# Rescheduling of the side transposes (q, k and head outputs) within each head's four steps of the attention loop, with matching changes to the order on ScalarE, VectorE and TensorE and to the first output-projection filler

A Trainium2 kernel in raw Bass, reviewed for correctness before it was run.

## The reference

~~~python
import math
import jax, jax.numpy as jnp
from jax import lax
import numpy as np
D_MODEL = 1024
BATCH = 1
SEQ = 512
DEPTH = 2
N_MIXERS = 2
QK_DIM = 64
V_DIM = 2 * QK_DIM
N_HEADS = D_MODEL // V_DIM
ROPE_DIM = QK_DIM // 4
ROPE_THETA = 500000.0
Q_BLOCK = 128
POOL_WINDOWS = (2, 4, 8, 16)
N_POOL_GROUPS = len(POOL_WINDOWS)
POOL_GROUP = D_MODEL // N_POOL_GROUPS
D_FF = 4 * D_MODEL
EPS = 1e-6
LAMBDA_STD = 0.1
kernel_name = "hybrid_diffattn_multiscale_pool_encoder"
def rmsnorm(x, g):
    xf = x.astype(jnp.float32)
    y = xf * lax.rsqrt(jnp.mean(xf * xf, axis=-1, keepdims=True) + EPS) * g.astype(jnp.float32)
    return y.astype(x.dtype)
def lambda_init_fn(layer_idx):
    return 0.8 - 0.6 * math.exp(-0.3 * layer_idx)
def rope_tables(positions):
    inv_freq = ROPE_THETA ** (-jnp.arange(0, ROPE_DIM, 2, dtype=jnp.float32) / ROPE_DIM)
    ang = positions.astype(jnp.float32)[..., None] * inv_freq
    return jnp.cos(ang)[:, None], jnp.sin(ang)[:, None]
def partial_rope(x, cos, sin):
    half = ROPE_DIM // 2
    xf = x.astype(jnp.float32)
    x1, x2, xp = xf[..., :half], xf[..., half:ROPE_DIM], xf[..., ROPE_DIM:]
    rot = jnp.concatenate([x1 * cos - x2 * sin, x2 * cos + x1 * sin, xp], axis=-1)
    return rot.astype(x.dtype)
def diff_attention(h, cos, sin, w_qkv, w_o, q_gain, k_gain, lam_q1, lam_k1, lam_q2, lam_k2,
                   sub_gain, lambda_init):
    B, S, D = h.shape
    qkv = h @ w_qkv
    q, k, v = qkv[..., :D], qkv[..., D:2 * D], qkv[..., 2 * D:]
    q = q.reshape(B, S, N_HEADS, 2, QK_DIM).transpose(3, 0, 2, 1, 4)
    k = k.reshape(B, S, N_HEADS, 2, QK_DIM).transpose(3, 0, 2, 1, 4)
    v = v.reshape(B, S, N_HEADS, V_DIM).transpose(0, 2, 1, 3)
    q = partial_rope(rmsnorm(q, q_gain), cos, sin)
    k = partial_rope(rmsnorm(k, k_gain), cos, sin)
    scale = 1.0 / math.sqrt(QK_DIM)
    lam = (jnp.exp(jnp.sum(lam_q1.astype(jnp.float32) * lam_k1.astype(jnp.float32)))
           - jnp.exp(jnp.sum(lam_q2.astype(jnp.float32) * lam_k2.astype(jnp.float32)))
           + lambda_init)
    n_blk = S // Q_BLOCK
    qb = q.reshape(2, B, N_HEADS, n_blk, Q_BLOCK, QK_DIM).transpose(3, 0, 1, 2, 4, 5)
    def attend_block(q_blk):
        s = jnp.einsum('mbhqd,mbhkd->mbhqk', q_blk, k).astype(jnp.float32) * scale
        p = jax.nn.softmax(s, axis=-1)
        a = p[0] - lam * p[1]
        return jnp.einsum('bhqk,bhkv->bhqv', a.astype(v.dtype), v)
    o = lax.map(attend_block, qb)
    o = o.transpose(1, 2, 0, 3, 4).reshape(B, N_HEADS, S, V_DIM)
    o = rmsnorm(o, sub_gain) * (1.0 - lambda_init)
    o = o.transpose(0, 2, 1, 3).reshape(B, S, N_HEADS * V_DIM)
    return o @ w_o
def multiscale_pool(h, w_group, ch_scale):
    B, S, D = h.shape
    hf = h.astype(jnp.float32)
    cs = jnp.concatenate([jnp.zeros((B, 1, D), jnp.float32), jnp.cumsum(hf, axis=1)], axis=1)
    t = jnp.arange(S)
    pooled = []
    for g, w in enumerate(POOL_WINDOWS):
        lo = jnp.clip(t - w // 2, 0, S)
        hi = jnp.clip(t + w // 2, 0, S)
        csg = cs[..., g * POOL_GROUP:(g + 1) * POOL_GROUP]
        tot = jnp.take(csg, hi, axis=1) - jnp.take(csg, lo, axis=1)
        cnt = (hi - lo).astype(jnp.float32)[None, :, None]
        pooled.append(tot / cnt)
    mean = jnp.concatenate(pooled, axis=-1)
    diff = (mean - hf).astype(h.dtype).reshape(B, S, N_POOL_GROUPS, POOL_GROUP)
    y = jnp.einsum('bsgc,gcd->bsgd', diff, w_group).reshape(B, S, D)
    return y * ch_scale
def sqrelu_mlp(h, w1, w2):
    return jnp.square(jax.nn.relu(h @ w1)) @ w2
def setup_inputs(seed: int = 0) -> dict:
    key = jax.random.key(seed)
    ks = jax.random.split(key, 20)
    n_attn = (DEPTH + N_MIXERS - 1) // N_MIXERS
    n_pool = DEPTH // N_MIXERS
    f32 = jnp.float32
    nrm = lambda k, shape, s: jax.random.normal(k, shape, f32) * s
    x = jax.random.normal(ks[0], (BATCH, SEQ, D_MODEL), f32)
    offsets = jax.random.randint(ks[1], (BATCH, 1), 0, 4096, dtype=jnp.int32)
    positions = (offsets + jnp.arange(SEQ, dtype=jnp.int32)[None, :]).astype(jnp.int32)
    return {
        "x": x,
        "positions": positions,
        "norm_mix": 1.0 + nrm(ks[2], (DEPTH, D_MODEL), 0.05),
        "norm_mlp": 1.0 + nrm(ks[3], (DEPTH, D_MODEL), 0.05),
        "attn_w_qkv": nrm(ks[4], (n_attn, D_MODEL, 3 * D_MODEL), D_MODEL ** -0.5),
        "attn_w_o": nrm(ks[5], (n_attn, N_HEADS * V_DIM, D_MODEL), (N_HEADS * V_DIM) ** -0.5),
        "attn_q_gain": 1.0 + nrm(ks[6], (n_attn, QK_DIM), 0.05),
        "attn_k_gain": 1.0 + nrm(ks[7], (n_attn, QK_DIM), 0.05),
        "attn_lam_q1": nrm(ks[8], (n_attn, QK_DIM), LAMBDA_STD),
        "attn_lam_k1": nrm(ks[9], (n_attn, QK_DIM), LAMBDA_STD),
        "attn_lam_q2": nrm(ks[10], (n_attn, QK_DIM), LAMBDA_STD),
        "attn_lam_k2": nrm(ks[11], (n_attn, QK_DIM), LAMBDA_STD),
        "attn_sub_gain": 1.0 + nrm(ks[12], (n_attn, V_DIM), 0.05),
        "pool_w": nrm(ks[13], (n_pool, N_POOL_GROUPS, POOL_GROUP, POOL_GROUP), POOL_GROUP ** -0.5),
        "pool_scale": 0.5 + nrm(ks[14], (n_pool, D_MODEL), 0.05),
        "mlp_w1": nrm(ks[15], (DEPTH, D_MODEL, D_FF), D_MODEL ** -0.5),
        "mlp_w2": nrm(ks[16], (DEPTH, D_FF, D_MODEL), D_FF ** -0.5),
    }
def reference(x, positions, norm_mix, norm_mlp, attn_w_qkv, attn_w_o, attn_q_gain, attn_k_gain,
              attn_lam_q1, attn_lam_k1, attn_lam_q2, attn_lam_k2, attn_sub_gain,
              pool_w, pool_scale, mlp_w1, mlp_w2):
    cos, sin = rope_tables(positions)
    for i in range(DEPTH):
        j = i // N_MIXERS
        h = rmsnorm(x, norm_mix[i])
        if i % N_MIXERS == 0:
            y = diff_attention(h, cos, sin, attn_w_qkv[j], attn_w_o[j], attn_q_gain[j], attn_k_gain[j],
                               attn_lam_q1[j], attn_lam_k1[j], attn_lam_q2[j], attn_lam_k2[j],
                               attn_sub_gain[j], lambda_init_fn(i))
        else:
            y = multiscale_pool(h, pool_w[j], pool_scale[j])
        x = x + y.astype(x.dtype)
        h = rmsnorm(x, norm_mlp[i])
        x = x + sqrelu_mlp(h, mlp_w1[i], mlp_w2[i]).astype(x.dtype)
    return x
_drawn_inputs = setup_inputs
def setup_inputs(seed=0):
    import zlib
    import numpy as np
    out = dict(_drawn_inputs(seed))
    spreads = {}
    factors = {'attn_lam_k1': 8.0, 'attn_lam_q2': 8.0}
    for name, (base, spread) in spreads.items():
        noise = np.random.default_rng([zlib.crc32(name.encode()), seed]).standard_normal(out[name].shape)
        drawn = base * np.exp(spread * noise) if base else spread * noise
        out[name] = __import__('jax').numpy.asarray(drawn.astype(out[name].dtype))
    for name, factor in factors.items():
        out[name] = (out[name] * factor).astype(out[name].dtype)
    return out
~~~

## The kernel before

This version passed the check below.

Parts that the change does not touch are left out, as marked.

~~~python
import math
from contextlib import ExitStack
import numpy as np
import concourse.bass as bass
from concourse import mybir
F32 = mybir.dt.float32
F32R = mybir.dt.float32r
I32 = mybir.dt.int32
ALU = mybir.AluOpType
ACT = mybir.ActivationFunctionType
AX = mybir.AxisListType
P = 128
D = 1024
S = 512
DFF = 4096
QK = 64
VD = 128
NH = D // VD
ROPE = QK // 4
HALF = ROPE // 2
THETA = 500000.0
WINDOWS = (2, 4, 8, 16)
NG = len(WINDOWS)
GW = D // NG
EPS = 1e-6
NC = D // P
NT = S // P
BANK = 512
SLAB = 8 * BANK
PIECE = SLAB // 4
FB = 512
NB = DFF // FB
CH = FB // P
LAMBDA_INIT = 0.8 - 0.6 * math.exp(-0.3 * 0)
PAD = max(WINDOWS) // 2
BW = P + 2 * PAD
STEPS = NH * NT
PROJ = ((0, 0), (1, 0), (2, 0), (0, 1), (1, 1), (2, 1))
AHEAD = 3
SUMMED = (8, 5, 7)
ADDED = (0, 7, 11, 17)
F_V, F_Y, F_END = 8, 12, 20
W_O_PARTS = (
    ((20, (0, 1)), (22, (2, 3))),
    ((19, (0, 1)), (21, (2,)), (22, (3,))),
    ((23, (0, 1, 2)), (24, (3,))),
    ((25, (0, 1)), (26, (2, 3))),
    ((27, (0, 1)), (28, (2, 3, 4))),
    ((29, (0, 1, 2)), (30, (3,))),
    ((30, (0, 1)), (31, (2,)), (33, (3,))),
    ((31, (0, 1, 2)), (32, (3,)), (33, (4,))))
X_SUMMED = (18, 18, 21, 22, 25, 26, 29, 30)
X_ADDED = (25, 26, 29, 30, 33, 33, 34, 34)
W_O_DONE = [parts[-1][1][-1] + 1 for parts in W_O_PARTS]
def filler_steps():
    at = {(u // 2, u % 2): u * 11 // 16 for u in range(2 * F_V)}
    at |= {(F_V + u // 2, u % 2): 11 + u * 7 // 8 for u in range(2 * (F_Y - F_V))}
    for f in range(F_Y, F_END):
        at |= {(f, u): step for u, (step, _) in enumerate(W_O_PARTS[f - F_Y])}
    return at
FILL = filler_steps()
TAKE = {f: max(step for (g, _), step in FILL.items() if g == f) + 1 for f in range(F_END)}
TAKE |= {f: max(TAKE[f], TAKE[F_V - 1] + 2) for f in range(F_V, F_Y)}
SPLIT = {4: (0, 1, 2, 3), 5: (4, 6, 6, 8), 6: (13, 14, 15, 19), 7: (26, 29, 31, 32), 8: (34, 34, 35, 35)}
LAST = STEPS + 6
MAP_BANKS = 2
def side_turns():
    seq = [(-1, "q", 0), (-1, "k", 0)]
    for i in range(1, LAST):
        h, phase = divmod(i, NT)
        if phase == 1 and h + 1 < NH:
            seq.append((i, "q", h + 1))
        if phase == 2 and h + 1 < NH:
            seq.append((i, "k", h + 1))
        if phase == 0 and 0 <= h - 2 < NH:
            seq.append((i, "o", h - 2))
    return seq
BACK = {NT * h + 7: h for h in range(NH)}
SIDE = side_turns()
SIDE_NO = {(what, n): k for k, (_, what, n) in enumerate(SIDE)}
EXTRA = {step: (what, n) for step, what, n in SIDE if step >= 0}
WO0 = 6
MLP0 = WO0 + 2
H_AT = (0, 2, 1, 3, 4, 5, 6, 7)
POOLS = MLP0 + NB
MLP1 = POOLS + 1
HALF_T = S // 2
A11, A12, A22, S1, S2, S3, S4 = "A11", "A12", "A22", "S1", "S2", "S3", "S4"
B11, B12, B21, B22, T1, T2, T3, T4 = "B11", "B12", "B21", "B22", "T1", "T2", "T3", "T4"
PRODUCTS = ((A11, B11), (S3, T3), (S2, T2), (S1, T1), (A12, B21), (S4, B22), (A22, T4))
NP = len(PRODUCTS)
P1, P7, P6, P5, P2, P3, P4 = range(NP)
PRODUCT_BANK = (4, 6, 0, 2, 4, 6, 2)
BANK_FREED = {P2: P1, P3: P7, P4: P5}
W2_ORDER = (B11, T1, T3, T2, B21, B22, T4)
W2_LO_ORDER = (B11, T3, T1, T2, B21, B22, T4)
W2_LO_FIRST = (B11, T3, T2, T1, B21, B22, T4)
PLAIN_ORDER = (B11, B12, B22, B21)
HI_HOME = {B11: 0, B21: 0, T3: 1, B22: 1, T2: 2, T4: 2, T1: 3}
PLAIN_HOME = {B11: 0, B12: 1, B21: 2, B22: 3}
PIECES = (B11, B12, B21, B22)
PIECE_FREED = {B11: P1, B12: P7, B21: P2, B22: P3}
T_ORDER = (T1, T3, T2, T4)
U_ORDER = (A11, S3, S2, S1, A12, S4, A22)
S_ORDER = (S3, S1, S2, S4)
UNITS = ((0, 0), (1, 0), (2, 0), (3, 0), (2, 1), (3, 1), (0, 1), (1, 1))
NU = len(UNITS)
SUM_HOME = {(0, 0): P2, (1, 0): P4, (1, 1): P1, (0, 1): P3}
def plain(b):
    return b % NB == NB - 1
# ... lines 111 to 127 left out
def build_trunk(nc, x, positions, norm_mix, norm_mlp, w_qkv, w_o, q_gain, k_gain, lam_q1, lam_k1,
                lam_q2, lam_k2, sub_gain, pool_w, pool_scale, w1, w2, out):
    ctx = ExitStack()
    with ctx:
# ... lines 132 to 147 left out
        def inside(base, *wanted):
            made = []
            for name, shape, dt in wanted:
                made.append(at(name, shape, dt, base))
                base += size(shape)
            return made
        def sem(name):
            return ctx.enter_context(nc.semaphore(name))
# ... lines 156 to 167 left out
        x_kept, y_part = inside(h_region, ("x_kept", [P, NC, S], F32), ("y_part", [P, NC, S], F32))
        (qkn,) = inside(qk_region, ("qkn", [P, NH, 2, NT, P], F32))
        oT = inside(qk_region, *[(f"oT{h}", [P, 2, S], F32R) for h in range(NH)])
        u_raw, u_hi, s_raw, s_hi, a11_lo = inside(
            qk_region, ("u_raw", [P, CH, S], F32), ("u_hi", [P, CH, S], F32R), ("s_raw", [P, 4, 2, HALF_T], F32),
# ... lines 173 to 251 left out
        pair = [ctx.enter_context(nc.psum_tensor(f"pair{k}", [P, 2, BANK], F32)) for k in range(2)]
        bank = [pair[k // 2][:, k % 2, :] for k in range(4)]
        bank += [ctx.enter_context(nc.psum_tensor(f"bank{k}", [P, BANK], F32)) for k in range(4, 8)]
# ... lines 255 to 310 left out
        back_kept = sem("back_kept")
        o_squared = sem("o_squared")
        o_v_done = sem("o_v_done")
        o_normed = sem("o_normed")
# ... lines 315 to 405 left out
        def _(sp):
# ... lines 407 to 425 left out
            def load_w2(b):
                for n in (B11, B12, B22, B21) if b == 0 else PIECES:
                    if b == 0:
                        sp.wait_ge(wo_ready, 2 * NC)
                    elif first(b):
                        sp.wait_ge(y_ready, y_at(b))
                    else:
# ... lines 433 to 437 left out
            for b in range(2 * NB - 1):
                if b == NB - 2:
# ... lines 440 to 446 left out
                    load_w1(NB + 1, (2, 3))
                elif b == 2 * NB - 2:
                    load_w2(b + 1)
                elif b == 0:
                    load_w2(1)
                    load_w1(2, range(4))
                elif b != NB - 1:
                    load_w1(b + 2, (0, 1))
                    load_w2(b + 1)
# ... lines 456 to 469 left out
        def _(pool):
# ... lines 471 to 487 left out
            T = [ropet[:, n, :] for n in range(16)]
            ang, whole, rem, low, turns_, part, cnt = T[4], T[5], T[6], T[7], T[8], T[9], T[10]
            MAGIC = 1.5 * 2.0 ** 23
            TWO_PI = 2.0 * math.pi
            LIMIT = 3.1415925
# ... lines 493 to 573 left out
            qk_root(2 * NT - 1)
            for i in range(LAST + 1):
                if i >= 8 and (i - 8) % NT == 0:
                    h = (i - 8) // NT
                    pool.wait_ge(o_v_done, h + 1)
# ... lines 579 to 582 left out
                for c in range(NC):
# ... lines 584 to 587 left out
                    if X_SUMMED[c] == i:
                        pool.wait_ge(proj_done, NT * WO0)
                        g.tensor_tensor(x_kept[:, c, :], f32(hT_hi[:, c, :]), f32(hT_lo[:, c, :]), ALU.add)\
                            .then_inc(x_summed, 1)
                for f in range(F_V):
                    if TAKE[f] + 1 == i:
                        qk_root(2 * NT + f)
                for f in range(F_V):
                    if TAKE[f] == i:
                        qk_square(2 * NT + f)
            def norm_sums(m):
# ... lines 599 to 611 left out
            def w2_sum(b, n):
                if n == T1:
# ... lines 614 to 617 left out
                    one, two = B12, B11
                elif n == T3:
                    pool.wait_ge(w2_loaded[B22], 16 * (b + 1))
                    pool.wait_ge(t_done, t_at(b) + 1)
                    one, two = B22, B12
                elif n == T2:
                    one, two = B22, T1
                else:
# ... lines 626 to 681 left out
        def _(act):
# ... lines 683 to 707 left out
            def w2_hi(b, n):
# ... lines 709 to 715 left out
                else:
                    home = HI_HOME[n]
                    if n in (B21, B22, T4):
                        act.wait_ge(y_ready, y_at(b) + 2 * (P1, P7, P6)[home] + 2)
                    elif not first(b):
                        act.wait_ge(y_ready, y_at(b - 1) + 2 * (P2, P3, P4, P5)[home] + 2)
                a.activation(b_hi[home][:], w2_raw[n][:], ACT.Copy).then_inc(w2_hi_done, 1)
# ... lines 723 to 745 left out
            def qk_copy(n, src, tile):
# ... lines 747 to 751 left out
                a.activation(qs[n % 4][:], src[:], ACT.Copy, scale=in_r[:, n % NT:n % NT + 1]).then_inc(qk_copied, 1)
            def v_hi_part(half, t, src, tile):
                act.wait_ge(proj_done, tile + 1)
                if half:
                    act.wait_ge(qk_ready, 4 * NT)
                a.activation(val[half][:, 0, t, :], src[:], ACT.Copy, scale=in_r[:, t:t + 1]).then_inc(v_hi_done, 1)
            def keep_turn(what, n):
                hi, _ = turn_dst(what, n)
                if what == "map":
# ... lines 761 to 765 left out
                act.wait_ge(side_turned, SIDE_NO[what, n] + 1)
                if what in "qk" and n >= 2:
                    act.wait_ge(scored, NT * (n - 1))
                a.activation(hi, turn_bank(what, n)[:], ACT.Copy, scale=turn_scale(what)).then_inc(side_kept, 1)
            def late_columns(n):
                with nc.allow_non_contiguous_dma("gains, norm vectors as columns, a few KB"):
# ... lines 772 to 779 left out
                    for k in (2 * n - 4, 2 * n - 3):
                        act.dma_start(gcol[:, k, :], (norm_mlp[0], norm_mix[1], norm_mlp[1], pool_scale)[k]
                                      .rearrange("(c p) -> p c", p=P)).then_inc(gains_loaded, 16)
            for s in range(AHEAD):
                for t in range(NT):
                    if s == 1 and t < 2:
                        split_hi(2, 2 * t, 0)
                        split_hi(2, 2 * t + 1, 0)
                    if s == 2:
                        split_hi(3, t, 1)
                    if s == 0 and t == 2:
                        act.wait_ge(rope_reduced, 1)
                        a.activation(ropet[:, 2:4, :], ropet[:, 0:2, :], ACT.Sin).then_inc(rope_act, 1)
# ... lines 793 to 799 left out
                    else:
                        v_hi_part(0, t, bank[tile % 4], tile)
                        if t == 1:
                            act.wait_ge(cols_ready, 1)
                            keep_turn("q", 0)
                        if t == 2:
                            keep_turn("k", 0)
                if s == 1:
                    act.wait_ge(lam_exp, 1)
                    a.activation(lam_e[:, 0:2], lam_e[:, 2:4], ACT.Exp).then_inc(lam_act, 1)
            def exps(i):
                if i >= 2:
                    act.wait_ge(turned, i - 1)
                for m in range(2):
                    act.wait_ge(max_done, 2 * i + m + 1)
                    a.activation(probs[i % 2][:, m, :], bank[m][:], ACT.Exp,
                                 bias=nmax[:, i % 2, m:m + 1],
                                 accum_out=lsum[:, i, m:m + 1]).then_inc(exp_done, 1)
                act.wait_ge(exp_done, 2 * i + 1)
                if i >= 2:
                    act.wait_ge(mix_known, i - 1)
                a.activation(l0n[:, i % 2, :], lsum[:, i, 0:1], ACT.Copy, scale=neg_lam[:, 0:1]).then_inc(l0_scaled, 1)
            def keep_values(h):
                act.wait_ge(pv_done, 2 * h + 2)
                if h:
                    act.wait_ge(back_turned, h)
                a.activation(ov[:], bank[5][:], ACT.Copy).then_inc(ov_kept, 1)
            def keep_back(h):
                act.wait_ge(back_turned, h + 1)
                if h:
                    act.wait_ge(side_turned, SIDE_NO["o", h - 1] + 1)
                    act.wait_ge(o_v_done, h)
                a.activation(oc[:], bank[4][:], ACT.Copy).then_inc(back_kept, 1)
                a.activation(osq[:], bank[4][:], ACT.Square).then_inc(o_squared, 1)
            for i in range(LAST + 1):
                if i in BACK:
                    keep_values(BACK[i])
                if EXTRA.get(i - 1, "q")[0] == "o":
                    keep_turn(*EXTRA[i - 1])
                for f in range(F_Y, F_END):
                    if TAKE[f] == i:
                        c = f - F_Y
                        act.wait_ge(x_summed, c + 1)
                        act.wait_ge(wo_ready, c + 1)
                        a.activation(y_part[:, c, :], bank[6 + f % 2][:], ACT.Copy).then_inc(y_kept, 1)
                if 2 <= i < STEPS + 2:
                    keep_turn("map", i - 2)
                if i < STEPS:
                    exps(i)
                if i in EXTRA and EXTRA[i][0] != "o":
                    keep_turn(*EXTRA[i])
                if i in BACK:
                    keep_back(BACK[i])
                for f in range(F_Y):
                    if TAKE[f] == i and f < F_V:
                        qk_copy(2 * NT + f, bank[6 + f % 2], NT * AHEAD + f)
                    elif TAKE[f] == i:
                        v_hi_part(1, f - F_V, bank[6 + f % 2], NT * AHEAD + f)
                for s, steps in SPLIT.items():
                    for k in range(4):
                        if steps[k] == i:
                            split_hi(s, k, s % 2)
            def norm_tile(m, c):
                norm_hi(m, c)
                norm_square(m, c)
            def norm_ready(m, c):
                done, count = ((wo_added, 0), (xt_added, 0), (pool_added, 0))[m]
                act.wait_ge(done, count + c + 1)
            def norm_hi(m, c):
                norm_ready(m, c)
                a.activation(hT_hi[:, c, :], xT[:, c, :], ACT.Copy, scale=gcol[:, m, c:c + 1]).then_inc(n_hi, 1)
            def norm_square(m, c):
                norm_ready(m, c)
                if c >= 4:
                    act.wait_ge(n_summed, ADDED[m] + max(1, c - 4))
                elif m:
                    act.wait_ge(n_stat, NT * m)
                a.activation(nsq[:, c % 4, :], xT[:, c, :], ACT.Square).then_inc(n_squared, 1)
            for c in range(NC):
                norm_tile(0, c)
            def spread_copy(m):
                act.wait_ge(n_spread, m + 1)
                a.activation(r_bc[:], bank[(6 + 4 * m) % 8][:], ACT.Copy).then_inc(n_rbc, 1)
            def square(b, f):
                act.wait_ge(z_done, b * CH + f + 1)
                a.activation(u_raw[:, f, :], u_raw[:, f, :], ACT.Square).then_inc(u_done, 1)
            def part_hi(b, n):
                if n in S_ORDER:
                    act.wait_ge(s_done, s_at(b) + S_ORDER.index(n) + 1)
                else:
                    act.wait_ge(u_done, CH * b + (2 if n == A11 else CH))
                a.activation(u_part_hi[n], u_part[n], ACT.Copy).then_inc(u_hi_done, 1)
# ... lines 892 to 989 left out
        def _(dve):
# ... lines 991 to 1071 left out
            def qk_norm(n):
                half, which, t = n // 8, n // 4 % 2, n % 4
                dve.wait_ge(qk_r_done, n + 1)
                full, turn = [P, 4, 2, QK], [P, 4, 2, ROPE]
                r = qk_r[:, n % 2, :].rearrange("p (h m) -> p h m", m=2).unsqueeze(3).to_broadcast(full)
                cos_t = rope_c[which][:, t, :].unsqueeze(1).unsqueeze(1).to_broadcast(turn)
                sin_t = rope_s[which][:, t, :].unsqueeze(1).unsqueeze(1).to_broadcast(turn)
                dst = qkn[:, 4 * half:4 * half + 4, which, t, :].rearrange("p h (m d) -> p h m d", m=2)
                if n < 2 * NT:
# ... lines 1081 to 1089 left out
            def v_lo_part(half, t, src):
                dve.wait_ge(v_hi_done, NT * half + t + 1)
                v.scalar_tensor_tensor(val[half][:, 1, t, :], src[:], in_r[:, t:t + 1], f32(val[half][:, 0, t, :]),
                                       ALU.mult, ALU.subtract)\
                    .then_inc(v_lo_done, 1)
            def turn_lo(what, n):
                hi, lo = turn_dst(what, n)
                src = turn_bank(what, n)[:]
# ... lines 1098 to 1111 left out
            lam_sum[1].then_inc(lam_exp, 1)
            for s in range(AHEAD):
                for t in range(NT):
                    n = NT * s + t
                    if s == 1 and t < 2:
                        split_lo(2, 2 * t, 0)
                        split_lo(2, 2 * t + 1, 0)
                    if s == 2:
                        split_lo(3, t, 1)
                    if n < 2 * NT:
                        qk_sum(n)
                    if 1 <= n <= 2 * NT:
                        qk_norm(n - 1)
                    if n >= 2 * NT:
                        v_lo_part(0, t, bank[n % 4])
                    if n == 2 * NT:
                        turn_lo("q", 0)
                    if n == 2 * NT + 2:
                        turn_lo("k", 0)
                if s == 1:
                    finish_columns()
            def maxima(i):
                dve.wait_ge(scored, i + 1)
                if i >= 2:
                    dve.wait_ge(exp_done, 2 * (i - 1))
                for m in range(2):
                    v.tensor_reduce(nmax[:, i % 2, m:m + 1], bank[m][:], AX.X, ALU.max, negate=True).then_inc(max_done, 1)
            def mix_root(i):
                dve.wait_ge(exp_done, 2 * i + 2)
                v.reciprocal(rl1[:, i % 2:i % 2 + 1], lsum[:, i, 1:2]).then_inc(mix_rooted, 1)
            def mix_factor(i):
                dve.wait_ge(mix_rooted, i + 1)
                dve.wait_ge(l0_scaled, i + 1)
                v.tensor_tensor(mixc[:, i % 2, :], l0n[:, i % 2, :], rl1[:, i % 2:i % 2 + 1], ALU.mult)\
                    .then_inc(mix_known, 1)
            def combine(i):
                q = i % 2
                dve.wait_ge(mix_known, i + 1)
                v.scalar_tensor_tensor(probs[q][:, 0, :], probs[q][:, 1, :], mixc[:, q, :], probs[q][:, 0, :],
                                       ALU.mult, ALU.add).then_inc(a_done, 1)
            for i in range(LAST + 1):
                if EXTRA.get(i - 1, "o")[0] != "o":
                    turn_lo(*EXTRA[i - 1])
                for f in range(F_V, F_Y):
                    if TAKE[f] + 1 == i:
                        v_lo_part(1, f - F_V, bank[6 + f % 2])
                if 1 <= i <= STEPS:
                    mix_root(i - 1)
                if i < STEPS:
                    maxima(i)
                if EXTRA.get(i - 1, "q")[0] == "o":
                    turn_lo(*EXTRA[i - 1])
                if i >= 8 and (i - 8) % NT == 0:
                    h = (i - 8) // NT
                    mine = lsum[:, NT * h:NT * h + NT, 0]
                    v.scalar_tensor_tensor(o_sq[:], mine, EPS, mine, ALU.mult, ALU.mult)
                    dve.wait_ge(o_squared, h + 1)
                    link(v.tensor_reduce(o_ss[:], osq[:].rearrange("p (t d) -> p t d", t=NT), AX.X, ALU.add))
                    if h:
                        dve.wait_ge(o_normed, h)
                    v.scalar_tensor_tensor(o_v[:], o_ss[:], 1.0 / VD, o_sq[:], ALU.mult, ALU.add).then_inc(o_v_done, 1)
                if 1 <= i <= STEPS:
                    mix_factor(i - 1)
                if 2 <= i < STEPS + 2:
                    turn_lo("map", i - 2)
                if 1 <= i <= STEPS:
                    combine(i - 1)
                for f in range(F_V):
                    if TAKE[f] + 1 == i:
                        qk_sum(2 * NT + f)
                    if TAKE[f] + 2 == i:
                        qk_norm(2 * NT + f)
                for s, steps in SPLIT.items():
                    for k in range(4):
                        if steps[k] + 1 == i:
                            split_lo(s, k, s % 2)
            def add_wo(c):
                dve.wait_ge(wo_ready, NC + c + 1)
                dve.wait_ge(x_added, c + 1)
                v.tensor_tensor(xT[:, c, :], y_part[:, c, :], bank[c][:], ALU.add).then_inc(wo_added, 1)
            def norm_lo(m, c):
                dve.wait_ge(n_hi, NC * m + c + 1)
                v.scalar_tensor_tensor(hT_lo[:, c, :], xT[:, c, :], gcol[:, m, c:c + 1], f32(hT_hi[:, c, :]),
                                       ALU.mult, ALU.subtract).then_inc(n_lo, 1)
            dve.wait_ge(pv_done, 2 * NH)
            for c in range(NC):
                add_wo(c)
# ... lines 1199 to 1209 left out
            def part_sum(b, n):
                done = s_at(b) + S_ORDER.index(n)
                if n == S3:
                    dve.wait_ge(u_done, CH * b + 2)
                    one, two, op = A11, "A21", ALU.subtract
                elif n == S1:
                    dve.wait_ge(u_done, CH * b + CH)
                    one, two, op = "A21", A22, ALU.add
                elif n == S2:
                    dve.wait_ge(s_done, done)
                    one, two, op = S1, A11, ALU.subtract
# ... lines 1221 to 1272 left out
            def down_phase(b):
# ... lines 1274 to 1292 left out
                for idx in (P5, P2, P3, P4):
                    gather(b, idx, 0)
                    gather(b, idx, 1)
                    if b == 0 and idx in (P5, P4):
                        w1_lo(b + 1, (P5, P4).index(idx))
            def sums(b):
# ... lines 1299 to 1442 left out
        def _(pe):
# ... lines 1444 to 1455 left out
                        pe.wait_ge(h_lo_done, max(H_AT[k] for k in range(n - 3)) + 1)
                    for c in range(4):
                        last = nc.tensor.transpose(bank[4 + n % 4][:, c * P:(c + 1) * P],
                                                   x_nat[:, t, (4 * half + c) * P:(4 * half + c + 1) * P], ident[:])
                    last.then_inc(x_in_turned, 1)
            def project(tile, dst, pieces=range(4)):
                s, t = divmod(tile, NT)
                hi, lo = w_hi[s % 2], w_lo[s % 2]
                for c in range(2 * pieces[0], 2 * pieces[-1] + 2):
                    if t == 0 and c % 2 == 0:
                        pe.wait_ge(w_lo_done, 4 * s + c // 2 + 1)
                    if s == 0 and c % 4 == 0:
                        pe.wait_ge(h_lo_done, H_AT[2 * t + c // 4] + 1)
                    cols = slice(t * P, (t + 1) * P)
                    last = three(dst[:], hT_hi[:, c, cols], hT_lo[:, c, cols],
                                 hi[:, c * BANK:(c + 1) * BANK], lo[:, c * BANK:(c + 1) * BANK],
                                 c == 0, c == NC - 1)
                if pieces[-1] == 3:
                    last.then_inc(proj_done, 1)
            def turn(what, n):
                if what == "map":
                    pe.wait_ge(a_done, n + 1)
                    src = [probs[n % 2][:, 0, t * P:(t + 1) * P] for t in range(NT)]
                elif what == "o":
                    pe.wait_ge(o_normed, n + 1)
                    src = [oc[:, t * P:(t + 1) * P] for t in range(NT)]
                else:
                    which = "qk".index(what)
                    pe.wait_ge(qk_ready, 2 * NT * (n // (NH // 2)) + NT * which + NT)
                    src = [qkn[:, n, which, t, :] for t in range(NT)]
                if what == "map" and n >= MAP_BANKS:
                    pe.wait_ge(turn_lo_done, n - MAP_BANKS + 1)
                if what != "map":
                    k = SIDE_NO[what, n]
                    if what == "o":
                        pe.wait_ge(o_squared, n + 1)
                    if k:
                        pe.wait_ge(side_lo_done, k)
                    else:
                        pe.wait_ge(h_lo_done, 2 * NT)
                for t in range(NT):
                    last = nc.tensor.transpose(turn_bank(what, n)[:, t * P:(t + 1) * P], src[t], ident[:])
                last.then_inc(turned if what == "map" else side_turned, 1)
            def turn_back(h):
                pe.wait_ge(ov_kept, h + 1)
                pe.wait_ge(side_lo_done, SIDE_NO[("k", h + 2) if h < NH - 2 else ("o", h - 1)] + 1)
                for t in range(NT):
                    n = NT * h + t
                    first_slot = min(n % 3, (n ^ 1) % 3)
                    col = (t // 2 * 2 + (n % 3 != first_slot)) * P
                    last = nc.tensor.transpose(bank[4][:, t * P:(t + 1) * P], ov[:, col:col + P], ident[:])
                last.then_inc(back_turned, 1)
            def keep_turning(n):
                for _ in range(n):
                    nc.tensor.transpose(bank[0][:, 0:P], ident[:], ident[:])
            keep_turning(8)
            pe.wait_ge(in_rows_loaded, 16)
            nc.tensor.transpose(bank[1][:, 0:NC], in_rows[0:NC, :], ident[0:NC, 0:NC]).then_inc(in_col_turned, 1)
            turn_in(0)
            pe.wait_ge(pos_rows_ready, 1)
            nc.tensor.transpose(bank[2][:, 0:NT], pos_rows[0:NT, :], ident[0:NT, 0:NT]).then_inc(pos_turned, 1)
            keep_turning(2)
            turn_in(1)
            pe.wait_ge(w_hi_done, 1)
            pe.wait_ge(h_lo_done, 1)
            for c in range(2):
                mm(bank[0][:], hT_hi[:, c, 0:P], w_hi[0][:, c * BANK:(c + 1) * BANK], start=c == 0)
                mm(bank[0][:], hT_lo[:, c, 0:P], w_hi[0][:, c * BANK:(c + 1) * BANK])
            pe.wait_ge(w_lo_done, 1)
            for c in range(2):
                mm(bank[0][:], hT_hi[:, c, 0:P], w_lo[0][:, c * BANK:(c + 1) * BANK])
            for t, pieces in ((1, (0,)), (0, (1,)), (1, (1,)), (2, (0, 1)), (0, (2,)), (1, (2,)), (2, (2,)),
                              (3, (0, 1, 2)), (0, (3,)), (1, (3,)), (2, (3,)), (3, (3,))):
                project(t, bank[t], pieces)
                if (t, pieces) in ((1, (0,)), (1, (1,))):
                    turn_in(2 + pieces[0])
            for tile in range(NT, NT * AHEAD):
                if tile >= 4:
                    pe.wait_ge(qk_copied, tile - 3)
                project(tile, bank[tile % 4])
                if tile == 2 * NT + 1:
                    turn("q", 0)
                if tile == 2 * NT + 2:
                    turn("k", 0)
            def scores(i):
                h, t = divmod(i, NT)
# ... lines 1542 to 1552 left out
            def values(p):
                h, late = divmod(p, 2)
                half = h // (NH // 2)
                pe.wait_ge(turn_lo_done, 2 * p + 2)
                if not late:
# ... lines 1558 to 1569 left out
            def filler(f, part):
                dst = bank[6 + f % 2]
                if part == 0:
                    g = f - 2
                    if 0 <= g < F_V:
                        pe.wait_ge(qk_copied, 2 * NT + g + 1)
                    elif F_V <= g < F_Y:
                        pe.wait_ge(v_lo_done, NT + g - F_V + 1)
                    elif g >= F_Y:
                        pe.wait_ge(y_kept, g - F_Y + 1)
                c = f - F_Y
                if f < F_Y:
                    project(NT * AHEAD + f, dst, (2 * part, 2 * part + 1))
                else:
                    for k in W_O_PARTS[c][part][1]:
# ... lines 1585 to 1590 left out
                slot = (WO0 + k // 4) % 2
                cols = slice(k % 4 * D + c * P, k % 4 * D + (c + 1) * P)
                return three(dst[:], w_hi[slot][:, cols], w_lo[slot][:, cols], oT[k][:, 0, :], oT[k][:, 1, :],
                             start, stop)
            def w_o_rest(cs, ks):
                for c in cs:
                    for k in ks:
                        if c == 0:
                            pe.wait_ge(w_lo_done, 4 * WO0 + k + 1)
                            pe.wait_ge(side_lo_done, SIDE_NO["o", k] + 1)
                        if k >= W_O_DONE[c]:
                            last = w_o_part(bank[c], c, k, k == W_O_DONE[c], k == NH - 1)
                    if ks[-1] == NH - 1:
                        last.then_inc(wo_ready, 1)
            for i in range(LAST):
                if i < 2:
                    pe.wait_ge(v_lo_done, 2 * i + 2)
                now = [part for part, step in FILL.items() if step == i]
                if i < STEPS:
                    scores(i)
                if i == STEPS + 1:
                    pe.wait_ge(exp_done, 2 * STEPS)
                    w_o_rest((0, 1), (4, 5))
                if i == STEPS + 2:
                    pe.wait_ge(turn_lo_done, STEPS)
                    w_o_rest((2, 3), (4, 5))
                if 2 <= i < STEPS + 2:
                    turn("map", i - 2)
                for part in now[:1]:
                    filler(*part)
                values_first = not now and i < STEPS
                valued = i % 2 == 0 and 4 <= i < STEPS + 4
                if valued and values_first:
                    values(i // 2 - 2)
                if i in EXTRA and EXTRA[i][0] != "o":
                    turn(*EXTRA[i])
                if i == STEPS + 3:
                    w_o_rest((0, 1), (6,))
                if i in BACK:
                    turn_back(BACK[i])
                if valued and not values_first:
                    values(i // 2 - 2)
                for part in now[1:]:
                    filler(*part)
                if i == STEPS + 3:
                    w_o_rest((2, 3), (6,))
                    pe.wait_ge(y_kept, NC)
                    w_o_rest((6, 7), (4, 5, 6))
                if i in EXTRA and EXTRA[i][0] == "o":
                    turn(*EXTRA[i])
            def up_part(b, f, c):
                cols = slice(c * FB + f * P, c * FB + (f + 1) * P)
                return three(up_bank(b, f)[:], w_hi[0][:, cols], w_lo[0][:, cols], hT_hi[:, c, :], hT_lo[:, c, :],
                             c == 0, c == NC - 1)
            def up_last(b, f):
                for c in range(4, NC):
                    if f == 0 and c % 2 == 0:
                        pe.wait_ge(w_lo_done, 4 * w1_slab(b) + c // 2 + 1)
                    if f == 0 and first(b):
                        pe.wait_ge(n_lo, NC * 2 * (b // NB) + c + 1)
                    last = up_part(b, f, c)
                last.then_inc(h1_ready, 1)
            def up(b):
                for k in range(2):
                    pe.wait_ge(w_lo_done, 4 * w1_slab(b) + k + 1)
                    for f in range(CH):
                        if k == 0:
                            idx, tt = ((P6, 0), (P6, 1), (P4, 0), (P4, 1))[f]
                            pe.wait_ge(y_added, y_at(b - 1) + 2 * idx + tt + 1)
                        up_part(b, f, 2 * k)
                        last = up_part(b, f, 2 * k + 1)
                    last.then_inc(up_piece, 1)
                for f in range(CH):
                    up_last(b, f)
            def first_tiles(b, cs):
                m = 2 * (b // NB)
                for c in cs:
                    pe.wait_ge(n_lo, NC * m + c + 1)
                    if c % 2 == 0:
                        pe.wait_ge(w_lo_done, 4 * w1_slab(b) + c // 2 + 1)
                    for f in range(min(c + 1, CH)):
                        for c2 in range(c + 1) if f == c else (c,):
                            last = up_part(b, f, c2)
                            if f == CH - 1 and c2 % 2:
                                last.then_inc(up_piece, 1)
                            if f == c == CH - 1 and c2 == 2:
                                for t in range(NT):
                                    stat(m, t)
# ... lines 1679 to 1699 left out
            def unit(b, n, ks=range(CH)):
                t, nh = UNITS[n]
                dst = bank[(4 + n % 4 + 4 * (b // NB)) % 8]
                if n >= 4 and ks[0] == 0:
                    pe.wait_ge(y_added, y_at(b) + n - 3)
                cols = slice(t * P, (t + 1) * P)
# ... lines 1706 to 1728 left out
            def first_units(b):
# ... lines 1730 to 1732 left out
                unit(b, 1, (3,))
            pe.wait_ge(ov_kept, NH)
            w_o_rest((5,), (4, 5, 6))
            w_o_rest(range(4), (7,))
# ... lines 1737 to 1860 left out
_INS = ["x", "positions", "norm_mix", "norm_mlp", "attn_w_qkv", "attn_w_o", "attn_q_gain", "attn_k_gain",
        "attn_lam_q1", "attn_lam_k1", "attn_lam_q2", "attn_lam_k2", "attn_sub_gain", "pool_w", "pool_scale",
        "mlp_w1", "mlp_w2"]
_ONE_LAYER = {"attn_w_qkv", "attn_w_o", "attn_q_gain", "attn_k_gain", "attn_lam_q1", "attn_lam_k1",
              "attn_lam_q2", "attn_lam_k2", "attn_sub_gain", "pool_w", "pool_scale"}
def kernel(**inputs):
# ... lines 1867 to 1870 left out
    for name in _INS:
        a = np.ascontiguousarray(inputs[name])
        arrays[f"in_{name}"] = a
        ap = nc.dram_tensor(f"in_{name}", a.shape, mybir.dt.from_np(a.dtype), kind="ExternalInput").ap()
        args.append(ap[0] if name in _ONE_LAYER else ap)
    args.append(nc.dram_tensor("out", (1, S, D), F32, kind="ExternalOutput").ap())
    build_trunk(nc, *args)
# ... lines 1878 to 1880 left out
~~~

## The change

The attention loop shares one side bank between the transposes of q, k and the normalised head output. The change moves the q turn to phase 0, so that it fills the time while a head's output is being normalised, and moves the output turn to phase 1. All side turns then take one uniform place in each engine's step. The wait protecting the back-turned values moves to the turn that now follows them, and the first w_o filler is spread over three steps starting earlier.

~~~diff
--- before.py
+++ after.py
@@ -40,9 +40,9 @@
 SUMMED = (8, 5, 7)
 ADDED = (0, 7, 11, 17)
 F_V, F_Y, F_END = 8, 12, 20
 W_O_PARTS = (
-    ((20, (0, 1)), (22, (2, 3))),
+    ((18, (0, 1)), (20, (2,)), (22, (3,))),
     ((19, (0, 1)), (21, (2,)), (22, (3,))),
     ((23, (0, 1, 2)), (24, (3,))),
     ((25, (0, 1)), (26, (2, 3))),
     ((27, (0, 1)), (28, (2, 3, 4))),
@@ -65,16 +65,16 @@
 LAST = STEPS + 6
 MAP_BANKS = 2
 def side_turns():
     seq = [(-1, "q", 0), (-1, "k", 0)]
-    for i in range(1, LAST):
+    for i in range(LAST):
         h, phase = divmod(i, NT)
-        if phase == 1 and h + 1 < NH:
+        if phase == 0 and h + 1 < NH:
             seq.append((i, "q", h + 1))
+        if phase == 1 and 0 <= h - 2 < NH:
+            seq.append((i, "o", h - 2))
         if phase == 2 and h + 1 < NH:
             seq.append((i, "k", h + 1))
-        if phase == 0 and 0 <= h - 2 < NH:
-            seq.append((i, "o", h - 2))
     return seq
 BACK = {NT * h + 7: h for h in range(NH)}
 SIDE = side_turns()
 SIDE_NO = {(what, n): k for k, (_, what, n) in enumerate(SIDE)}
@@ -833,10 +833,8 @@
                 a.activation(osq[:], bank[4][:], ACT.Square).then_inc(o_squared, 1)
             for i in range(LAST + 1):
                 if i in BACK:
                     keep_values(BACK[i])
-                if EXTRA.get(i - 1, "q")[0] == "o":
-                    keep_turn(*EXTRA[i - 1])
                 for f in range(F_Y, F_END):
                     if TAKE[f] == i:
                         c = f - F_Y
                         act.wait_ge(x_summed, c + 1)
@@ -845,17 +843,18 @@
                 if 2 <= i < STEPS + 2:
                     keep_turn("map", i - 2)
                 if i < STEPS:
                     exps(i)
-                if i in EXTRA and EXTRA[i][0] != "o":
+                for f in range(F_V, F_Y):
+                    if TAKE[f] == i:
+                        v_hi_part(1, f - F_V, bank[6 + f % 2], NT * AHEAD + f)
+                if i in EXTRA:
                     keep_turn(*EXTRA[i])
                 if i in BACK:
                     keep_back(BACK[i])
-                for f in range(F_Y):
-                    if TAKE[f] == i and f < F_V:
+                for f in range(F_V):
+                    if TAKE[f] == i:
                         qk_copy(2 * NT + f, bank[6 + f % 2], NT * AHEAD + f)
-                    elif TAKE[f] == i:
-                        v_hi_part(1, f - F_V, bank[6 + f % 2], NT * AHEAD + f)
                 for s, steps in SPLIT.items():
                     for k in range(4):
                         if steps[k] == i:
                             split_hi(s, k, s % 2)
@@ -1149,19 +1148,17 @@
                 dve.wait_ge(mix_known, i + 1)
                 v.scalar_tensor_tensor(probs[q][:, 0, :], probs[q][:, 1, :], mixc[:, q, :], probs[q][:, 0, :],
                                        ALU.mult, ALU.add).then_inc(a_done, 1)
             for i in range(LAST + 1):
-                if EXTRA.get(i - 1, "o")[0] != "o":
-                    turn_lo(*EXTRA[i - 1])
                 for f in range(F_V, F_Y):
                     if TAKE[f] + 1 == i:
                         v_lo_part(1, f - F_V, bank[6 + f % 2])
+                if i - 1 in EXTRA:
+                    turn_lo(*EXTRA[i - 1])
                 if 1 <= i <= STEPS:
                     mix_root(i - 1)
                 if i < STEPS:
                     maxima(i)
-                if EXTRA.get(i - 1, "q")[0] == "o":
-                    turn_lo(*EXTRA[i - 1])
                 if i >= 8 and (i - 8) % NT == 0:
                     h = (i - 8) // NT
                     mine = lsum[:, NT * h:NT * h + NT, 0]
                     v.scalar_tensor_tensor(o_sq[:], mine, EPS, mine, ALU.mult, ALU.mult)
@@ -1486,10 +1483,10 @@
                 if what == "map" and n >= MAP_BANKS:
                     pe.wait_ge(turn_lo_done, n - MAP_BANKS + 1)
                 if what != "map":
                     k = SIDE_NO[what, n]
-                    if what == "o":
-                        pe.wait_ge(o_squared, n + 1)
+                    if what == "q" and n >= 2 or what == "o" and n >= NH - 3:
+                        pe.wait_ge(o_squared, n - 1 if what == "q" else n + 1)
                     if k:
                         pe.wait_ge(side_lo_done, k)
                     else:
                         pe.wait_ge(h_lo_done, 2 * NT)
@@ -1621,9 +1618,9 @@
                 values_first = not now and i < STEPS
                 valued = i % 2 == 0 and 4 <= i < STEPS + 4
                 if valued and values_first:
                     values(i // 2 - 2)
-                if i in EXTRA and EXTRA[i][0] != "o":
+                if i in EXTRA:
                     turn(*EXTRA[i])
                 if i == STEPS + 3:
                     w_o_rest((0, 1), (6,))
                 if i in BACK:
@@ -1635,10 +1632,8 @@
                 if i == STEPS + 3:
                     w_o_rest((2, 3), (6,))
                     pe.wait_ge(y_kept, NC)
                     w_o_rest((6, 7), (4, 5, 6))
-                if i in EXTRA and EXTRA[i][0] == "o":
-                    turn(*EXTRA[i])
             def up_part(b, f, c):
                 cols = slice(c * FB + f * P, c * FB + (f + 1) * P)
                 return three(up_bank(b, f)[:], w_hi[0][:, cols], w_lo[0][:, cols], hT_hi[:, c, :], hT_lo[:, c, :],
                              c == 0, c == NC - 1)
~~~

## The check

The check is the build for the chip, then a run in the instruction-level simulator with its race detector on. The run must end, and the outputs must be finite and agree with the reference within bounds. The ways it can end:

A. it passes
B. a data race: two accesses to the same memory (SBUF, PSUM or DRAM) that nothing orders, a PSUM bank conflict among them
C. a semaphore race: a wait that different increments can meet, or an increment or clear that is not ordered with a wait and can change what the wait sees
D. deadlock or hang: instructions wait on each other for ever, whether the build finds the cycle, the simulator stops, or the run times out
E. NaN or inf turns up in an output or on the way
F. wrong values: finite, but they differ from the reference by more than the check allows
G. a read of memory that was never written or still holds another tile's data, or an access out of bounds
H. the build refuses the kernel: no space, an operand or instruction that the hardware rules do not allow, or a check of the builder such as low-precision accumulation
I. the chip stops the program with an error

## The review, before the run

**New side order.** `side_turns()` now gives q1 at step 0, k1 at 2, q2 at 4, k2 at 6, q3 at 8, o0 at 9, k3 at 10, and so on. The last entries are q7 at 24, o4 at 25, k7 at 26, then o5, o6 and o7 at 29, 33 and 37. In general q n runs at step 4(n-1), and o n runs at 4n+9. `BACK` still puts `turn_back(h)` at step 4h+7, so back 0 is at 7 and back 1 at 11.

**Least trusted place: the moved guard in `turn`.** `turn_back(h)` writes `bank[4]`, which ScalarE reads twice in `keep_back(h)`. The second read does `.then_inc(o_squared, 1)`. The side turns appear to share that bank: `turn_back` waits on `side_lo_done` before writing it. The next side turn must therefore wait for those reads.

Before the change that turn was o n, which waited for `o_squared >= n + 1`. Now q is next. The last back turn before q n, at step 4n-4, is h = n-3, at step 4n-5. The guard needed is n >= 3 with `o_squared >= n - 2`.

The code says `what == "q" and n >= 2` and waits for `n - 1`. With numbers:
- q2 at step 4 waits for `o_squared >= 1`.
- The only increments shown come from `keep_back`, one per head; VectorE's `dve.wait_ge(o_squared, h + 1)` confirms that count.
- `keep_back(0)` is in ScalarE's step 7 and begins with `act.wait_ge(back_turned, h + 1)`.
- `back_turned` is incremented by `turn_back(0)`, in TensorE's step 7.
- TensorE is held at step 4 in `turn("q", 2)`, earlier in its own program.

This is a cycle. As the Trainium skill's "Trainium Architecture — The Big Picture" states, each engine has its own instruction stream and they meet only through semaphores, so TensorE cannot skip ahead to step 7. `values(0)` is also behind the wait at step 4, because `values_first` is false when filler 3 runs. `pv_done` then stays at 0, and ScalarE would stop in `keep_values(0)` at the latest.

No q from n = 2 upward can be satisfied: q3 at step 8 would need head 1's back turn at step 11. The other half of the condition shows the intended number. `what == "o" and n >= NH - 3` leaves o0 to o4 to be covered by q3 to q7. That matches q n waiting for n-2, not n-1.

**Earlier steps, in case something fails first.**
- q1 at step 0 waits for `side_lo_done >= 2`, which k0 supplies in the prologue. `qk_ready >= 4` is met too.
- k1 at step 2 waits for `side_lo_done >= 3`, from VectorE's step 1.
- ScalarE's `keep_turn("q", 2)` needs `scored >= 4`, met by `scores(3)`.
- No unordered access to bank 4 shows before step 4.

**Rest of the change.**
- `turn_back(h)` waits for k h+2 at step 4h+6, or for o h-1 at 4h+5 when h is 6 or 7. In both cases that is the last side turn before it.
- `keep_back(h)` waits on o h-1 at step 4h+5, which precedes it.
- ScalarE and VectorE take side turns in `SIDE` order, so the counts of `side_kept` and `side_lo_done` keep their meaning.
- Filler 12 at step 18 waits for `v_lo_done >= 7`, from VectorE's step 17. Bank 6 is then free.
- Its w_o pieces 0 and 1 are split by step 15, piece 2 by step 16 and piece 3 by step 20. o0 to o3 are finished by VectorE at steps 10, 14, 18 and 22, so parts 18, 20 and 22 can be met.
- `W_O_DONE[0]` stays 4 and `TAKE[12]` stays 23.
- `v_hi_part` and `v_lo_part` only move within their steps.
- Numerics and shapes are unchanged.

Chances: A 1%, B 1%, C 1%, D 95%, E 0%, F 1%, G 1%, H 0%, I 0%.

Forecast: D

## The result

The version deadlocked.

~~~text
DeadlockException: Deadlock detected!
simulate(): machine quiescent with 7 timeline(s) still parked — deadlock:
  core 0 I-1504: parked on SemWait { wait: SyncWait { sync_type: semaphore, id: 159, ant_name: Some("side_turned"), wait_mode: sem_ge_imm, wait_value: Some(5), wait_reg: None }, receive_overhead_ns: 4 }
  core 0 I-230: parked on SemWait { wait: SyncWait { sync_type: semaphore, id: 123, ant_name: Some("w_lo_done"), wait_mode: sem_ge_imm, wait_value: Some(21), wait_reg: None }, receive_overhead_ns: 0 }
  core 0 I-3332: parked on SemWait { wait: SyncWait { sync_type: semaphore, id: 160, ant_name: Some("side_kept"), wait_mode: sem_ge_imm, wait_value: Some(5), wait_reg: None }, receive_overhead_ns: 7 }
  core 0 I-3334: parked on DeviceAcquire { device: Engine { engine: DVE, component: WAIT_STAGE }, role: OTHER, parts: DeviceParts { mask: 65535, mode: 0 } }
  core 0 I-3336: parked on DeviceAcquire { device: Engine { engine: DVE, component: WAIT_STAGE }, role: OTHER, parts: DeviceParts { mask: 65535, mode: 0 } }
  core 0 I-6169: parked on SemWait { wait: SyncWait { sync_type: semaphore, id: 166, ant_name: Some("o_squared"), wait_mode: sem_ge_imm, wait_value: Some(1), wait_reg: None }, receive_overhead_ns: 12 }
  core 0 I-718: parked on SemWait { wait: SyncWait { sync_type: semaphore, id: 137, ant_name: Some("qk_copied"), wait_mode: sem_ge_imm, wait_value: Some(11), wait_reg: None }, receive_overhead_ns: 8 }
  Core 0: PE waits for ACT, ACT waits for PE.
  Core 0: PE is stuck at I-6169 (EventSemaphore, just before kernel.py:1494): o_squared (Sem166) is 0 and must be >= 1. ACT I-1564 (Activation, kernel.py:833) would add 1, but comes 40 instructions after I-1504, where ACT is stuck; 7 more instructions would add to it.
  Core 0: ACT is stuck at I-1504 (EventSemaphore, just before kernel.py:769): side_turned (Sem159) is 4 and must be >= 5. PE I-6173 (Matmult, kernel.py:1494) would add 1, but comes 4 instructions after I-6169, where PE is stuck; 19 more instructions would add to it.
  Core 0: SP is stuck at I-230 (DMACopy, kernel.py:416): w_lo_done (Sem123) is 20 and must be >= 21. DVE I-3361 (TensorScalarPtr, kernel.py:1012) would add 1, but comes 17 instructions after I-3332, where DVE is stuck; 79 more instructions would add to it.
  Core 0: PL is stuck at I-718 (EventSemaphore, just before kernel.py:557): qk_copied (Sem137) is 10 and must be >= 11. ACT I-1508 (Activation, kernel.py:752) would add 1, but comes 3 instructions after I-1504, where ACT is stuck; 5 more instructions would add to it.
[cut]
~~~

## The repair

A later version passed the same check. Against the failing version:

~~~diff
--- before.py
+++ after.py
@@ -1478,20 +1478,20 @@
                     src = [oc[:, t * P:(t + 1) * P] for t in range(NT)]
                 else:
                     which = "qk".index(what)
                     pe.wait_ge(qk_ready, 2 * NT * (n // (NH // 2)) + NT * which + NT)
                     src = [qkn[:, n, which, t, :] for t in range(NT)]
                 if what == "map" and n >= MAP_BANKS:
                     pe.wait_ge(turn_lo_done, n - MAP_BANKS + 1)
                 if what != "map":
                     k = SIDE_NO[what, n]
-                    if what == "q" and n >= 2 or what == "o" and n >= NH - 3:
-                        pe.wait_ge(o_squared, n - 1 if what == "q" else n + 1)
+                    if what == "q" and n >= 3 or what == "o" and n >= NH - 3:
+                        pe.wait_ge(o_squared, n - 2 if what == "q" else n + 1)
                     if k:
                         pe.wait_ge(side_lo_done, k)
                     else:
                         pe.wait_ge(h_lo_done, 2 * NT)
                 for t in range(NT):
                     last = nc.tensor.transpose(turn_bank(what, n)[:, t * P:(t + 1) * P], src[t], ident[:])
                 last.then_inc(turned if what == "map" else side_turned, 1)
             def turn_back(h):
                 pe.wait_ge(ov_kept, h + 1)
~~~

## Why

**The fault.** The change moves the guard on the back-turned values from the o turn to the q turn and gives it the wrong head number:

`if what == "q" and n >= 2 or what == "o" and n >= NH - 3:`
`pe.wait_ge(o_squared, n - 1 if what == "q" else n + 1)`

`side_turns()` puts q n at step 4(n-1), so q2 is at step 4. `BACK` puts head h's back turn at step 4h+7, so head 0's is at step 7. The q2 turn waits for `o_squared >= 1`, the square of head 0. That square belongs to a step three later.

**TensorE, in code order.** At step 4, `turn("q", 2)` reaches the `o_squared` wait. Its four transposes follow, and the last increments `side_turned`. `values(0)` comes later in the same step, since filler 3 makes `values_first` false. `turn_back(0)` follows at step 7.

**ScalarE, in code order.** At step 4, `keep_turn("q", 2)` waits for `side_turned >= SIDE_NO + 1`. The order q0, k0, q1, k1, q2 gives q2 number 4, so the wait is for 5. `keep_back(0)`, which increments `o_squared`, comes at step 7.

**The cycle.** TensorE waits for the ScalarE square, which lies behind ScalarE's own wait. ScalarE waits for the q2 transposes, which lie behind TensorE's wait. The tool prints this: `o_squared (Sem166) is 0 and must be >= 1` and `side_turned (Sem159) is 4 and must be >= 5`. A second cycle lies behind it: `keep_back(0)` also needs `back_turned` from TensorE's step 7.

**The other stuck engines follow from it.**
- VectorE needs `side_kept` 5, from the blocked `keep_turn`.
- Pool needs `qk_copied` 11. Eight copies come from the prologue, and fillers 0 and 1 make ten. Filler 2's copy is in ScalarE's step 4, after the blocked `keep_turn`.
- SP needs `w_lo_done` 21. Slabs 0 to 4 give 20, and the next split is in VectorE's step 5, behind its wait.

**The repair.** Its two lines are the whole difference, and that version passed. Changing `n - 1` to `n - 2` is what breaks the cycle. q3 at step 8 now waits for one square, made in ScalarE's step 7 from TensorE's step 7, and so on for each later head. Raising the threshold to `n >= 3` drops the q2 wait, which under `n - 2` would be a wait for 0. Changing only the threshold would leave q3 waiting for 2 squares, while head 1's square belongs to step 11 (not run).

This is a cure and does not merely silence the check. The last back turn before q n is that of head n-3, so `n - 2` squares cover every read of those values. The guard stays in force for every q that follows a back turn. q1 and q2 precede the first back turn and need none. No q turn falls between the back turns of heads 5 to 7 and the o turns of those heads, which keep their own wait.

The rest of the change is untouched by the repair and passed with it: the new `side_turns()`, the single `if i in EXTRA` on each engine, the moved `v_hi_part` and `v_lo_part`, and the new first row of `W_O_PARTS`.

**Not settled.** `turn_bank` is among the left-out lines. That the side turns share `bank[4]` is inferred from the waits in `turn_back` and from the guard itself. Whether dropping the q guard altogether would raise a race was not run.

## On a chip

It would hang on a chip too: TensorE and ScalarE would each sit at a semaphore wait that only the other can satisfy, and the execute would end in a timeout. This rests on the order in the code and on the Trainium skill's "Debugging Trainium Hangs", which lists an unsatisfiable set of semaphore waits as a cause of hangs; no chip run is shown.

## The review in hindsight

The review was right, in the letter and in the line. The deciding step was to put step numbers on both sides of the moved wait: "q2 at step 4 waits for `o_squared >= 1`" against "`keep_back(0)` is in ScalarE's step 7". It also derived the needed guard, "h = n-3" with `o_squared >= n - 2` from n = 3, which is exactly the repair. It used the `n >= NH - 3` half of the same condition as confirmation.

One omission is on ScalarE's side. The review says ScalarE "would stop in `keep_values(0)` at the latest", which is true but not where it stops. For the same step it notes that "ScalarE's `keep_turn("q", 2)` needs `scored >= 4`, met by `scores(3)`". It passes over the wait just above that one in the function, `act.wait_ge(side_turned, SIDE_NO[what, n] + 1)`.

That wait stops ScalarE at step 4 and closes a tighter cycle than the one through `back_turned`. Reading all the waits of `keep_turn` for q2 would have given the `side_turned >= 5` of the report. The verdict did not depend on it.

## What to carry to other kernels

When a wait moves from one operation to another in a software-pipelined loop, work out its count again from the steps: find the last access that the new waiter must follow, count the increments up to and including the one that marks its end, and check the wait against that count. Put the step of the waiter and the step of the increment side by side for the first trip on which the wait is active. If the increment comes later and the incrementing engine must first pass a wait on the waiter's own result, the loop deadlocks.
